# A change to a kernel

A Trainium2 kernel in raw Bass. Each change is traced through the code before it is run; then its result is given, and at the end why.

## The inputs

From the reference program:

~~~python
D_MODEL = 1024
BATCH = 1
SEQ = 256
DEPTH = 2
BRANCH_W = D_MODEL // 2
N_BRANCH = 3
SB_HDIM = 64
SB_HEADS = BRANCH_W // SB_HDIM
SB_QBLOCK = 128
MB_HDIM = 64
MB_HEADS = BRANCH_W // MB_HDIM
MB_BLOCK = 256
MB_TOPK = 3
MB_QCHUNK = 16
ROPE_THETA = 500000.0
ROPE_DIM = MB_HDIM // 4
ML_HEADS = 4
ML_HDIM = BRANCH_W // ML_HEADS
ML_CHUNK = 64
CONV_W = 4
N_GROUPS = 4
EXPERTS_PER_GROUP = 8
N_EXPERTS = N_GROUPS * EXPERTS_PER_GROUP
EXPERT_TOPK = 2
D_EXPERT = D_MODEL // 4
RMS_EPS = 1e-6
P_IN = 10 * BRANCH_W + 2 * ML_HEADS + N_BRANCH * D_MODEL
kernel_name = "hybrid_sb_moba_mlstm_hmoe"
_drawn_inputs = setup_inputs
def setup_inputs(seed: int = 0) -> dict:
    key = jax.random.key(seed)
    ks = jax.random.split(key, 20)
    def nrm(k, shape, scale):
        return jax.random.normal(k, shape, jnp.float32) * scale
    x = nrm(ks[0], (BATCH, SEQ, D_MODEL), 1.0)
    start = jax.random.randint(ks[1], (BATCH,), 0, 4096, dtype=jnp.int32)
    positions = (start[:, None] + jnp.arange(SEQ, dtype=jnp.int32)[None, :]).astype(jnp.int32)
    norm1_g = 1.0 + nrm(ks[2], (DEPTH, D_MODEL), 0.02)
    w_in = nrm(ks[3], (DEPTH, D_MODEL, P_IN), D_MODEL ** -0.5)
    qn_g = 1.0 + nrm(ks[4], (DEPTH, MB_HDIM), 0.02)
    kn_g = 1.0 + nrm(ks[5], (DEPTH, MB_HDIM), 0.02)
    conv_w = nrm(ks[6], (DEPTH, CONV_W, 2 * BRANCH_W), CONV_W ** -0.5)
    i_bias = nrm(ks[7], (DEPTH, ML_HEADS), 0.1)
    f_bias = jnp.linspace(3.0, 6.0, ML_HEADS, dtype=jnp.float32)[None, :] + nrm(ks[8], (DEPTH, ML_HEADS), 0.1)
    ml_gate_b = jnp.concatenate([i_bias, f_bias], axis=-1)
    w_branch = nrm(ks[9], (DEPTH, N_BRANCH, BRANCH_W, D_MODEL), BRANCH_W ** -0.5)
    w_out = nrm(ks[10], (DEPTH, D_MODEL, D_MODEL), D_MODEL ** -0.5)
    norm2_g = 1.0 + nrm(ks[11], (DEPTH, D_MODEL), 0.02)
    w_rg = nrm(ks[12], (DEPTH, D_MODEL, N_GROUPS), D_MODEL ** -0.5)
    b_rg = nrm(ks[13], (DEPTH, N_GROUPS), 0.01)
    w_re = nrm(ks[14], (DEPTH, D_MODEL, N_EXPERTS), D_MODEL ** -0.5)
    b_re = nrm(ks[15], (DEPTH, N_EXPERTS), 0.01)
    w1 = nrm(ks[16], (DEPTH, N_EXPERTS, D_MODEL, D_EXPERT), D_MODEL ** -0.5)
    w3 = nrm(ks[17], (DEPTH, N_EXPERTS, D_MODEL, D_EXPERT), D_MODEL ** -0.5)
    w2 = nrm(ks[18], (DEPTH, N_EXPERTS, D_EXPERT, D_MODEL), D_EXPERT ** -0.5)
    return {"x": x, "positions": positions, "norm1_g": norm1_g, "w_in": w_in,
            "qn_g": qn_g, "kn_g": kn_g, "conv_w": conv_w, "ml_gate_b": ml_gate_b,
            "w_branch": w_branch, "w_out": w_out, "norm2_g": norm2_g,
            "w_rg": w_rg, "b_rg": b_rg, "w_re": w_re, "b_re": b_re,
            "w1": w1, "w3": w3, "w2": w2}
def setup_inputs(seed=0):
    import zlib
    import numpy as np
    out = dict(_drawn_inputs(seed))
    spreads = {}
    factors = {'qn_g': 3.537, 'kn_g': 6.375, 'b_rg': 8.0, 'b_re': 6.714}
    for name, (base, spread) in spreads.items():
        noise = np.random.default_rng([zlib.crc32(name.encode()), seed]).standard_normal(out[name].shape)
        drawn = base * np.exp(spread * noise) if base else spread * noise
        out[name] = jnp.asarray(drawn.astype(out[name].dtype))
    for name, factor in factors.items():
        out[name] = (out[name] * factor).astype(out[name].dtype)
    return out
~~~

## The kernel

This version passes the check below. Parts that the changes do not touch are left out, as marked.

~~~python
from contextlib import ExitStack
import numpy as np
import concourse.bass as bass
from concourse import mybir
ALU = mybir.AluOpType
ACT = mybir.ActivationFunctionType
AX = mybir.AxisListType
F32 = mybir.dt.float32
F32R = mybir.dt.float32r
BF16 = mybir.dt.bfloat16
I32 = mybir.dt.int32
U32 = mybir.dt.uint32
P = 128
SEQ, D = 256, 1024
DEPTH = 2
NT = SEQ // P
NK = D // P
W = D // 2
# ... lines 19 to 27 left out
NG, NE, FE = 4, 32, D // 4
# ... lines 29 to 33 left out
SLOTS = 32
MAX_ROUNDS = SEQ // SLOTS
BATCH = 8
HALF = BATCH // 2
BATCHES = NE // BATCH
PAIRS = NE // 2
# ... lines 40 to 45 left out
TILES = P // SLOTS
# ... lines 47 to 50 left out
CHUNKS += [(f"g{i}", COL_GATE + i * CHUNK) for i in range(3 * D // CHUNK)]
INDEX = {name: i for i, (name, _) in enumerate(CHUNKS)}
BIG = [(n, c) for n, c in CHUNKS if n != "if"]
STREAM = [("in", c) for _, c in BIG] + [("branch", b) for b in range(3)] + [("out", n) for n in range(2)]
PLACE = {n: i for i, (n, _) in enumerate(BIG)}
# ... lines 56 to 92 left out
    def sb(self, name, shape, dt=F32):
        tile = self.nc.alloc_sbuf_tensor_at(name, shape, dt, offset=self.at)
        self.at += -(-int(np.prod(shape[1:])) * (2 if dt == BF16 else 4) // 32) * 32
        assert self.at <= self.end, (name, self.at, self.end)
        return tile
# ... lines 98 to 103 left out
def tensors(nc, ctx):
# ... lines 105 to 111 left out
    sb = whole.sb
    once_x = whole.again().sb("unit_over_x", [P, UNIT])
    t.x = sb("x_res", [P, NT, D])
# ... lines 115 to 118 left out
    t.fold, t.index, t.index_i = sb("fold", [P, SLOTS]), sb("index", [P, NE]), sb("index_i", [P, NE], I32)
    t.fold_two = sb("fold_two_matrices", [P, 2 * SLOTS])
    t.slot_no = sb("slot_no", [P, SLOTS])
# ... lines 122 to 137 left out
    sb = one.again().sb
    t.mbqk = sb("mb_qk", [P, 2, NT, W])
    t.sbk, t.sbv = sb("sb_kT", [P, NC, SEQ]), sb("sb_v", [P, NT, W])
    t.pre = sb("ml_pre_mb_qkT", [P, 2 * NC * (SEQ + 3)])
    t.mlqk = sb("ml_qk", [P, 2 * NC, SEQ])
    t.sbq = sb("sb_qT", [P, NC, SEQ])
    t.tri_strict = one.again().sb("tri_strict", [P, P])
    one_b = one.again()
    sb = one_b.sb
    units_one = sb("units_over_attention", [P, 4, UNIT])
    t.act1, t.u = sb("silu_h1", [P, 2, SLOTS]), sb("h3_weighted", [P, 2, SLOTS])
    t.lg = sb("logits", [P, NT, NR])
    t.gmax, t.gsum, t.gkmin = (sb(n, [P, NT]) for n in ("group_max", "group_sum", "group_key_min"))
    t.gexp, t.ohg, t.keyg = (sb(n, [P, NT, NG]) for n in ("group_exp", "group_pick", "group_key"))
    t.er, t.w1, t.w2 = (sb(n, [P, NT, NG]) for n in ("max_ratio", "first_w", "second_w"))
    t.oh1, t.oh2 = (sb(n, [P, NT, NE]) for n in ("first_pick", "second_pick"))
    t.tops, t.top_at = sb("top_logits", [P, NT, NG, EPG]), sb("top_places", [P, NT, NG, EPG], U32)
    t.A = sb("assigned", [P, NT, NE], BF16)
    t.most = sb("most_tokens", [P, 2])
    two = whole.part(73728)
    r = two.again()
    t.aT = [r.sb(f"xnT_{n}", [P, NK, SEQ], F32R) for n in ("high", "low")]
    branches = r.sb("branchT_parts", [P, 3, 2, NC, SEQ], F32R)
    t.brT = [branches[:, :, part] for part in range(2)]
    gates_at = r.at
    t.gates = r.sb("gates", [P, NC + 3 * NK, SEQ])
# ... lines 164 to 170 stand in the diff
    XT1 = r.sb("XT1", [P, NK, BATCH * SLOTS])
    t.wif, t.ifT = r.again().sb("w_if", [P, NK, SLOTS]), Region(nc, r.at + 1024, two.end).sb("if_by_feature", [P, SEQ])
    units_gate = r.sb("unit_over_gates", [P, UNIT])
# ... lines 174 to 180 stand in the diff
    t.xn_hi, t.xn_lo = ([first, second] for first, second in zip(xn_first, xn_second))
    units_split = split_buffers.sb("units_over_splits", [P, 6, UNIT])
    one_, split_ = ([b[:, i, :] for i in range(n)] for b, n in ((units_one, 4), (units_split, 6)))
    t.once = [once_y[:, :], once_XT1[:, :], once_selT[:, :], once_x[:, :]]
    t.ring = [one_[0], one_[2], one_[1], one_[3], units_branch[:, 0, :], units_branch[:, 1, :], t.ring_a[:, 2, :],
              units_gate[:, :], t.ring_a[:, 3, :], units_branch[:, 2, :], t.ring_a[:, 0, :], t.ring_a[:, 1, :]]
    t.ring += [split_[i] for i in (0, 3, 1, 4, 2, 5)]
    t.ring_a_at, t.split_at = [10, 11, 6, 8], 12
    three = whole.again()
    r = three.again()
    t.slot_i = r.sb("slot_no_i", [P, SLOTS], I32)
    t.trineg, t.negones = (r.sb(n, [P, P]) for n in ("trineg", "negones"))
    sb = three.again().sb
    t.ta, t.tb, t.tw = sb("attn_a", [P, 4, 384]), sb("attn_b", [P, 4, 384]), sb("attn_w", [P, 4, 384])
    r = three.again()
    t.softplus_hi, _, t.softplus_lo = (r.sb(n, [P, 4, 384], F32R) for n in ("softplus_high", "softplus_r", "softplus_low"))
    t.convw, t.convr = sb("conv_w", [P, 4 * 2 * NC]), sb("conv_rows", [4 * 2 * NC, P])
    sb = spare.sb
    t.qkg = sb("qk_gain", [P, 2, HD])
    t.mlb = sb("ml_bias", [P, 2 * ML_HEADS])
    t.hss, t.hrs = sb("head_sq", [P, 2, NT * HEADS]), sb("head_rstd", [P, 2, NT * HEADS])
    t.r4 = sb("rot_tmp", [P, 4, NT, HEADS, ROT])
    t.mxb, t.nmx, t.sums, t.rsum = (sb(n, [P, 4, 2]) for n in ("row_max", "neg_max", "row_sum", "inv_sum"))
    t.iff, t.lf, t.lft, t.Fc, t.av = (sb(n, [P, NT, ML_HEADS * k]) for n, k in
                                      (("if_pre", 2), ("log_f", 1), ("log_f_tmp", 1), ("F_cum", 1), ("a_row", 1)))
    t.flo, t.den, t.dneg = (sb(n, [P, 4, 2]) for n in ("floor", "den", "den_neg"))
    r = three.again()
    sb = r.sb
    t.xT = three.again().sb("xT_router", [P, NK, SEQ])
    t.XT = [sb("XT0", [P, NK, BATCH * SLOTS]), XT1]
    sel_at = r.at
    t.sel, t.selw = sb("select", [P, NT, HALF, 2, 2 * SLOTS], F32R), sb("select_weighted", [P, NT, BATCH, SLOTS])
    t.xg = [Region(nc, at, three.end).sb(f"x_grouped_{n}", [P, D]) for n, at in (("first", sel_at), ("second", r.at))]
    t.cw = [sb(f"slot_weight{i}", [P, BATCH * SLOTS]) for i in range(2)]
    t.h = sb("h", [P, FE])
    t.hid = [sb(f"hid{i}", [P, 2, 2, SLOTS]) for i in range(2)]
    t.ps_a = ctx.enter_context(nc.psum_tensor("ps_a", [P, 4, 512], F32))
    t.ps_b = ctx.enter_context(nc.psum_tensor("ps_b", [P, 4, 512], F32))
    t.mixer_sems, t.expert_sems, t.lasting_sems = (Sems(nc, ctx) for _ in range(3))
# ... lines 220 to 225 left out
def mixer_unit(sp, t, d, l, u, sem):
# ... lines 227 to 230 left out
    elif kind == "branch":
# ... lines 232 to 243 left out
def setup(nc, t, d):
# ... lines 245 to 250 left out
        for tt in range(NT):
# ... lines 252 to 257 left out
    def run_gpsimd(pool):
# ... lines 259 to 263 left out
        nc.gpsimd.iota(t.slot_i[:, :], pattern=[[1, SLOTS]], base=1, channel_multiplier=0).then_inc(constants, 1)
# ... lines 265 to 274 left out
    def run_tensor(pe):
        pe.wait_ge(constants, 1)
        for _ in range(16):
            nc.tensor.matmul(t.ps_a[:, 0, 0:P], t.ones[:, :], t.ones[:, :], start=True, stop=True)
        pe.wait_ge(constants, MASKED)
    def run_scalar(act):
        ch = Chain(act, ach)
        nc.scalar.preload_act_table_set(EXP_LN)
        for tt in range(NT):
# ... lines 284 to 288 left out
        ch.after(nc.scalar.activation(t.rs[:, :], t.msum[:, :], ACT.Ln, bias=t.eps[:, :], scale=1.0 / D))
        nc.scalar.activation(t.rs[:, :], t.rs[:, :], ACT.Exp, scale=-0.5).then_inc(rs_ready, 1)
        act.wait_ge(rs_ready, 1)
        for tt in range(NT):
            nc.scalar.activation(t.xs[:, tt, CHUNK:], t.x[:, tt, CHUNK:], ACT.Copy,
# ... lines 294 to 303 left out
        for tt in range(NT):
# ... lines 305 to 327 left out
        ch.after(v.scalar_tensor_tensor(out=t.ang[:, :, :], in0=t.turn[:, :, :], scalar=-c,
                                        in1=t.ang[:, :, :], op0=ALU.mult, op1=ALU.add))
    ch.after(v.tensor_scalar(t.turn[:, :, :], t.ang[:, :, :], np.pi / 2, -two_pi, ALU.is_gt, ALU.mult))
    ch.after(v.scalar_tensor_tensor(out=t.turn[:, :, :], in0=t.ang[:, :, :], scalar=np.pi / 2,
                                    in1=t.turn[:, :, :], op0=ALU.add, op1=ALU.add))
# ... lines 333 to 335 left out
def layer(nc, t, d, l):
    S = t.mixer_sems
# ... lines 338 to 340 left out
    mlpre = t.pre[:, :].rearrange("p (c n) -> p c n", n=SEQ + 3)
    mbqkT = t.pre[:, 0:2 * NC * SEQ].rearrange("p (q c n) -> p q c n", q=2, c=NC)
# ... lines 343 to 348 left out
    smalls, xn_split = S("small_loads"), S("xn_split")
    xT_done = S("xT_done")
    slot_in = [S(f"weights_in{i}") for i in range(MIX_RING)]
    hi_ready, lo_ready, part_used = S("high_ready"), S("low_ready"), S("part_used")
    begun, if_done, proj_copied, out_hi, xhi, merged_hi, merged_lo = (S(n) for n in (
        "first_high_and_zeros", "if_done", "proj_copied", "branch_high", "xn_high", "merged_high", "merged_low"))
    sb_split = S("sb_softplus_split")
    cw_t, cw_ready = S("convw_transposed"), S("convw_ready")
    conv_done, silu_done = S("conv_done"), S("silu_done")
    sb_z, sb_ln, sb_sp, sb_spm, sb_c, sb_w, sb_wm, sb_o, sb_e = (S(n) for n in (
        "sb_scores", "sb_log1p", "sb_softplus", "sb_softplus_masked", "sb_exponent", "sb_w",
        "sb_w_masked", "sb_out", "sb_out_copied"))
    mb_sq, mb_ss, mb_rs, mb_rot, mb_t, mb_tc = (S(n) for n in (
        "mb_squares", "mb_sums", "mb_rstd", "mb_rotated", "mb_transposed", "mb_T_copied"))
    mb_s, mb_m, mb_exp, mb_p, mb_pt, mb_w, mb_o, mb_e = (S(n) for n in (
        "mb_scores", "mb_max", "mb_exp", "mb_probs", "mb_probsT", "mb_probsT_copied", "mb_out", "mb_out_copied"))
    if_b, if_sp, lf_r, f_done, f_ready, abc, abc_used, d_ready, w_ready, fl_in, fl_ready = (S(n) for n in (
        "if_biased", "if_softplus", "log_f_ready", "F_done", "a_diag_ready", "a_rows", "a_rows_used", "d_ready",
        "w_ready", "floor_in", "floor_ready"))
    ml_s, ml_p, ml_pt, ml_w, ml_o, ml_e, sig = (S(n) for n in (
        "ml_scores", "ml_probs", "ml_probsT", "ml_probsT_copied", "ml_out", "ml_out_ready", "gates_ready"))
    merged, xm_added, ml_prod = S("merged"), S("x_mixed"), S("ml_product")
    ang_ready, trig_ready = S("angles_ready"), S("trig_ready")
    dch, ach = S("dve_chain"), S("act_chain")
    router_in, wr_ready = S("router_loads"), S("router_scaled")
    out_parts, if_T = S("out_parts"), S("if_T_copied")
    xg_ready = [S("x_grouped_first"), S("x_grouped_second")]
    x_tr, xT_act, xT_dve = S("x_transposed"), S("xT_by_scalar"), S("xT_by_vector")
    sq_done, msum_ready, rs_ready = S("sum_sq_done"), S("sum_sq_both"), S("rstd_ready")
    logits_done, exps_in, exps_done, picked, counted = (S(n) for n in (
        "logits_done", "exps_in", "exps_done", "picked", "counted"))
    S = t.expert_sems
    xn_hi_done, xn_lo_done, rounds_ready = S("xn_high_done"), S("xn_low_done"), S("rounds_ready")
    unit_in = [S(f"unit_in{i}") for i in range(len(t.once) + len(t.ring))]
    unit_used = S("unit_used")
    sel_ready, selw_ready = S("select_ready"), S("weighted_ready")
# ... lines 385 to 392 stand in the diff
    round_over, stored = S("round_over"), S("stored")
# ... lines 394 to 400 stand in the diff
    logits = [psA[:, tt, 0:NR] for tt in range(NT)]
    counts, most_of = psA[:, 3, :], psA[:, 2, 0:NE]
    SMALLS = 8
    ROUTER = 6
    order, used, steps = [], [], []
    banks, gathers = 0, 0
    h_used = []
    def hidden(e):
        steps.append(("hidden", (e, len(order))))
        for kind in ("w1", "w3"):
            order.append((kind, e))
            used.append((used[-1] if used else 0) + GROUPS)
    def hidden_T(e):
        nonlocal banks
        steps.append(("hT", (e, banks)))
        banks += 1
        h_used.append(banks)
    def outputs(p):
        steps.append(("y", (p, len(order))))
        order.extend((("w2", 2 * p), ("w2", 2 * p + 1)))
        used.extend(2 * [used[-1] + TILES])
    selecting = []
    def gather():
        nonlocal banks, gathers
        n, i = gathers // len(STEPS) + 1, gathers % len(STEPS)
# ... lines 426 to 434 left out
    for p in range(PAIRS):
        last = p == PAIRS - 1
# ... lines 437 to 463 left out
    outputs(PAIRS - 1)
    steps.append(("scatter", PAIRS - 1))
# ... lines 466 to 470 left out
    y_used = [used[n] for what, arg in steps if what == "y" for n in arg[1:]]
# ... lines 472 to 489 left out
    def of_hidden(w):
        return ps_x[:, 0:4 * SLOTS].rearrange("p (j w s) -> p w j s", j=2, w=2)[:, w]
# ... lines 492 to 495 left out
    def run_sync(sp):
# ... lines 497 to 500 left out
        def units_ahead(u):
# ... lines 502 to 505 left out
            elif u == 35:
                sp.wait_ge(mb_s, 2)
                load_unit(sp, ring_units[1])
            elif u == 37:
# ... lines 510 to 512 left out
            elif u == 38:
# ... lines 514 to 517 left out
            elif u == MIX_UNITS - 1:
# ... lines 519 to 574 left out
        with sp.Fori(0, rounds) as r:
            for i in range(RING, len(ring_units)):
                sp.wait_ge(unit_used, used[ring_units[i - RING]])
                load_unit(sp, ring_units[i])
            with sp.If(r + 1 < rounds):
                if not last_layer:
                    mixer_begins(sp, l + 1)
                sp.wait_ge(round_over, 3)
# ... lines 583 to 588 left out
        if not last_layer:
            mixer_begins(sp, l + 1)
            load_gain1(sp, t, d, l + 1)
            for u in range(MIX_RING):
                for at in (t.ring_a_at[u], t.split_at)[:1 if u else 2]:
                    sp.wait_ge(unit_used, max(c for n, c in enumerate(used) if place_of(n) == ONCE + at))
                mixer_unit(sp, t, d, l + 1, u, t.ahead[u])
        else:
            for tt in range(NT):
                for n in range(2):
                    c = slice(n * CHUNK, (n + 1) * CHUNK)
                    sp.wait_ge(x_out, 2 * tt + n + 1)
# ... lines 601 to 631 left out
    def run_tensor(pe):
        mm, tr = nc.tensor.matmul, nc.tensor.transpose
# ... lines 634 to 636 left out
        for b in range(4):
            if b == 2:
                pe.wait_ge(next_chain, 1 + NT)
            for k in (2 * b, 2 * b + 1):
                for tt in range(NT):
                    o = (k % 2) * SEQ + tt * P
# ... lines 643 to 658 left out
        def by_feature(i, pair, xT, q, rows):
            hi, lo = part(i)
            for k in range(2):
# ... lines 662 to 664 left out
                for s in range(4):
                    dst = pair[:, s // 2, (s % 2) * SEQ:(s % 2 + 1) * SEQ]
                    wh, wl = (w[:, k, s * P:(s + 1) * P] for w in (hi, lo))
                    xh, xl = (x[:, row, :] for x in xT)
                    mm(dst, wh, xh, start=row == 0 and s % 2 == 0, stop=False, skip_group_check=True)
                    mm(dst, wh, xl, start=False, stop=False, skip_group_check=True)
                    last = mm(dst, wl, xh, start=False, stop=row == rows - 1, skip_group_check=True)
            last.then_inc(part_used, 1)
        def project(name, parts=range(PARTS)):
            i = INDEX[name]
            pair = psP[:, 2 * (i % 2):2 * (i % 2) + 2, :]
            if i >= 2:
                pe.wait_ge(proj_copied, i - 1)
            if name == "if":
                for i in range(2):
                    for part in range(2):
                        for c in range(TILES):
                            ins = mm(pair[c * SLOTS:(c + 1) * SLOTS, 0, 0:SEQ], t.wif[:, 2 * c + i, :],
                                     aT[part][:, 2 * c + i, :].bitcast(F32), start=i == 0 and part == 0,
                                     stop=i == 1 and part == 1, skip_group_check=True)
# ... lines 685 to 692 left out
        def if_fold():
            pe.wait_ge(if_T, 1)
            pair = psP[:, 2 * (INDEX["if"] % 2):2 * (INDEX["if"] % 2) + 2, :]
            for tt in range(NT):
                ins = mm(pair[:, 1, tt * 2 * ML_HEADS:(tt + 1) * 2 * ML_HEADS], t.ifT[:, tt * P:(tt + 1) * P],
                         t.fold[:, 0:2 * ML_HEADS], start=tt == 0, stop=True, skip_group_check=True)
# ... lines 699 to 701 left out
        def sb_scores(g):
# ... lines 703 to 707 left out
            for hh in range(4):
                o, c = head(4 * g + hh)
                mm(psA[:, hh, 0:256], sbk[o:o + HD, c, 0:P], sbq[o:o + HD, c, :], start=True, stop=True)
                last = mm(psA[:, hh, 256:384], sbk[o:o + HD, c, P:], sbq[o:o + HD, c, P:], start=False, stop=True,
                          skip_group_check=True)
            last.then_inc(sb_z, 1)
        def sb_cumsum(g):
            pe.wait_ge(sb_split, 2 * (g + 1))
            for hh in range(4):
                for b in (t.softplus_hi, t.softplus_lo):
                    mm(psA[:, hh, 0:256], t.trineg_r[:, :], b[:, hh, 0:256], start=False, stop=True,
                       skip_group_check=True)
                    mm(psA[:, hh, P:256], t.negones_r[:, :], b[:, hh, 256:384], start=False, stop=True,
                       skip_group_check=True)
                    last = mm(psA[:, hh, 256:384], t.trineg_r[:, :], b[:, hh, 256:384], start=False, stop=True,
                              skip_group_check=True)
            last.then_inc(sb_c, 1)
        def weigh_values(g, v, done):
            for hh in range(4):
                h = 4 * g + hh
                o, _ = head(h)
                dst = psA[o:o + HD, hh - hh % 2, :]
                mm(dst[:, 0:256], v[:, 0, h * HD:(h + 1) * HD], tw[:, hh, 0:256], start=True, stop=True,
                   skip_group_check=True)
                last = mm(dst[:, P:256], v[:, 1, h * HD:(h + 1) * HD], tw[:, hh, 256:384], start=False, stop=True,
                          skip_group_check=True)
# ... lines 734 to 738 left out
        def mb_transposes():
            pe.wait_ge(mb_rot, 2)
            pe.wait_ge(abc_used, 1)
            for q in range(2):
                for c in range(NC):
                    for tt in range(NT):
                        o = (c % 2) * SEQ + tt * P
# ... lines 746 to 767 left out
        def ml_cumsum():
            pe.wait_ge(lf_r, 1)
            pe.wait_ge(sb_e, 2)
            mm(psA[:, 0, 0:4], t.tri[:, :], lf[:, 0, :], start=True, stop=True, skip_group_check=True)
            mm(psA[:, 0, 4:8], t.tri[:, :], lf[:, 1, :], start=False, stop=True, skip_group_check=True)
            mm(psA[:, 0, 4:8], t.ones[:, :], lf[:, 0, :], start=False, stop=True,
               skip_group_check=True).then_inc(f_done, 1)
# ... lines 775 to 787 left out
        def ml_out():
            pe.wait_ge(ml_w, 1)
            pe.wait_ge(proj_copied, INDEX["mlv"] + 1)
            for c in range(NC):
                mm(psA[:, c, 0:256], mlv[:, 0, c * P:(c + 1) * P], tw[:, c, 0:256], start=True, stop=False,
                   skip_group_check=True)
                last = mm(psA[:, c, P:256], mlv[:, 1, c * P:(c + 1) * P], tw[:, c, 256:384], start=False,
                          stop=True, skip_group_check=True)
            last.then_inc(ml_o, 1)
        npj = [len(CHUNKS)]
        def take_pair():
# ... lines 799 to 804 left out
            return psP[:, 2 * (n % 2):2 * (n % 2) + 2, :]
# ... lines 806 to 841 left out
        def out_tile(q):
            return out_part(pair[:, 0, :], 0, q, slice(0, CHUNK))
        def third_quarter(q):
            return out_part(pair[:, 1, 0:256], 1, q, slice(0, 256))
        def last_quarter(q):
            return out_part(psP[:, 3, 0:256], 1, q, slice(256, CHUNK))
# ... lines 848 to 851 left out
        def idle_work(count):
            for _ in range(count):
                mm(ps_y[:, 0:P], t.ident[:, :], t.ones[:, :], start=True, stop=True)
# ... lines 855 to 857 left out
        for b in range(2):
            for k in (2 * b, 2 * b + 1):
                for tt in range(NT):
                    o = (k % 2) * SEQ + tt * P
# ... lines 862 to 870 left out
        for tt in range(NT):
# ... lines 872 to 896 left out
        def x_to_sums(tt, n2):
            return mm(psP[:, 2 * tt + n2, :], t.ident[:, :], t.x[:, tt, n2 * CHUNK:(n2 + 1) * CHUNK], start=True,
                      stop=False, skip_group_check=True)
# ... lines 900 to 902 left out
        mm(counts[:, 0:2 * NE], t.tri_bf[:, :], t.A[:, :, :].rearrange("p t e -> p (t e)"), start=True, stop=True,
           skip_group_check=True)
        mm(counts[:, NE:2 * NE], t.ones_bf[:, :], t.A[:, 0, :], start=False, stop=True,
           skip_group_check=True).then_inc(counted, 1)
        for tt in range(NT):
# ... lines 908 to 910 left out
        def rows(bank, q):
            for i in range(2):
                k = 2 * q + i
                for tt in range(NT):
                    for part in (t.xn_hi, t.xn_lo):
                        last = mm(bank[:, i * 256:(i + 1) * 256], part[tt][:, k * P:(k + 1) * P],
                                  t.sel[:, tt, :, 0, :], start=tt == 0 and part is t.xn_hi,
                                  stop=tt == NT - 1 and part is t.xn_lo)
# ... lines 919 to 924 left out
        def select_T(bank, q):
            for j in range(2):
                for tt in range(NT):
                    o = j * SEQ + tt * P
# ... lines 929 to 931 left out
        def first_rows():
            for tt in range(NT):
                pe.wait_ge(sel_ready, tt + 1)
                pe.wait_ge(xn_hi_done, tt + 1)
                for k in range(NK):
                    if tt == 0 and k == NK // 2:
                        pe.wait_ge(counts_read, 1)
                    features = slice(k * P, (k + 1) * P)
                    mm(first_bank(k), t.xn_hi[tt][:, features], t.sel[:, tt, :, 0, :], start=tt == 0 and k % 2 == 0,
                       stop=False, skip_group_check=True)
                    if k == 0:
                        pe.wait_ge(xn_lo_done, tt + 1)
                    last = mm(first_bank(k), t.xn_lo[tt][:, features], t.sel[:, tt, :, 0, :], start=False,
                              stop=tt == NT - 1, skip_group_check=True)
                    if tt == NT - 1 and k % 2:
                        last.then_inc(rows_given, 1)
        def hidden(e, n):
            if e:
                pe.wait_ge(h_copied, e)
            else:
                pe.wait_ge(rows_act, 3)
                pe.wait_ge(rows_dve, 1)
            slots = slice(e % BATCH * SLOTS, (e % BATCH + 1) * SLOTS)
            xT = t.XT[e // BATCH % 2]
            units = [unit_buf(n + w).rearrange("p (k n) -> p k n", k=NK) for w in range(2)]
            arrived(pe, n)
            if e == NE - 1:
                idle_work(5)
            arrived(pe, n + 1)
            rows_each = NK // GROUPS
            for i in range(rows_each):
                for w in range(2):
                    for g in range(GROUPS):
                        c, k = GROUPS * w + g, rows_each * g + i
                        ins = mm(ps_h[c * SLOTS:(c + 1) * SLOTS, :], xT[:, k, slots], units[w][:, k, :],
                                 start=i == 0, stop=i == rows_each - 1, skip_group_check=True)
                        if i == rows_each - 1:
                            ins.then_inc(unit_used, 1)
        def outputs(p, n):
            if p == PAIRS - 2:
                idle_work(11)
            arrived(pe, n)
# ... lines 974 to 980 stand in the diff
                for n2 in range(2):
                    for e in range(2):
                        c = 2 * n2 + e
                        w2 = unit_buf(n + e)[:, j * D + n2 * 512:j * D + (n2 + 1) * 512]
                        ins = mm(ps_y[c * SLOTS:(c + 1) * SLOTS, :], t.hid[p % 2][:, e, j, :], w2, start=j == 0,
                                 stop=j == 1, skip_group_check=True)
                        if j == 1:
                            ins.then_inc(unit_used, 1)
        first_rows()
        pe.wait_ge(rounds_ready, 1)
        rounds = pe.value_load(t.rounds[0:1, 0:1], min_val=1, max_val=MAX_ROUNDS)
        with pe.Fori(0, rounds) as r:
            for what, arg in steps:
                if what == "hidden":
                    hidden(*arg)
                elif what == "y":
                    outputs(*arg)
                elif what == "first":
                    bank = first_step_bank(arg)
                    if arg == 0:
                        pe.wait_ge(selw_ready, NT)
                    else:
                        pe.wait_ge(sel_ready, 2 * NT)
                        pe.wait_ge(first_taken, 1)
                    (select_T(bank, arg - 1) if arg else slot_weights(bank)).then_inc(first_given, 1)
                elif what == "gather":
                    n, i, uses = arg
                    kind, k = STEPS[i]
                    if uses:
                        pe.wait_ge(taken, uses)
                    if kind == "rows":
                        pe.wait_ge(sel_ready, 2 * NT * n + NT)
                        last = rows(ps_x, k)
                    elif kind == "weights":
                        pe.wait_ge(selw_ready, NT * (n + 1))
                        last = slot_weights(ps_x)
                    else:
                        pe.wait_ge(sel_ready, 2 * NT * (n + 1))
                        last = select_T(ps_x, k)
# ... lines 1020 to 1038 stand in the diff
                    e, uses = arg
                    pe.wait_ge(h_copied, e + 1)
                    if uses:
                        pe.wait_ge(taken, uses)
                    for j in range(2):
                        o = 2 * j * SLOTS
                        last = mm(ps_x[:, o:o + 2 * SLOTS], t.h[:, j:FE:2], t.fold_two[:, :], start=True, stop=True)
                    last.then_inc(given, 1)
            with pe.If(r + 1 < rounds):
                pe.wait_ge(s_last, 4)
                pe.sem_inc(round_over, 1)
                pe.wait_ge(go_pe, 1)
                pe.sem_clear(go_pe)
                first_rows()
        if not last_layer:
            idle_work(20)
    def run_scalar(act):
        ch = Chain(act, ach)
        A = nc.scalar.activation
        splits = [1]
        def split(count):
            for _ in range(count):
                i = splits[0]
                splits[0] += 1
                if i >= MIX_PARTS:
                    return
# ... lines 1065 to 1071 left out
                A(mix_buf(whi, i), mix_raw(i), ACT.Copy).then_inc(hi_ready, 1)
        def x_high(b):
            act.wait_ge(t.gain_in, 16 * (l + 1))
            act.wait_ge(xT_done, b + 1)
            for k in (2 * b, 2 * b + 1):
                A(aT[0][:, k, :], psA[:, b, (k % 2) * SEQ:(k % 2 + 1) * SEQ], ACT.Copy,
# ... lines 1078 to 1081 left out
        def out_high(b, g, ready):
            act.wait_ge(ready, g + 1)
            A(brT[0][:, b, 2 * g:2 * g + 2, :], psA[:, 0:3:2, 0:256], ACT.Copy).then_inc(out_hi, 1)
        dest = {"sbq": (sbq, 1.0 / 8), "sbk": (sbk, 1.0), "sbv": (sbv, 1.0), "mbv": (mbv, 1.0), "mlv": (mlv, 1.0)}
        def copy(name):
# ... lines 1087 to 1091 left out
            src = psP[:, 2 * (i % 2):2 * (i % 2) + 2, :]
# ... lines 1093 to 1095 left out
            elif name in dest:
# ... lines 1097 to 1099 left out
            elif name in ("mbq", "mbk"):
                dst = mbqk[:, int(name == "mbk"), :, :]
            elif name in ("mlq", "mlk"):
                o = NC * int(name == "mlk")
                dst = mlpre[:, o:o + NC, 3:]
                src = src.rearrange("p b (c n) -> p (b c) n", n=SEQ)
            else:
                o = 0 if name == "mlo" else NC + 4 * int(name[1:])
                dst = gates[:, o:o + 4, :]
                src = src.rearrange("p b (c n) -> p (b c) n", n=SEQ)
            A(dst, src, ACT.Copy, scale=scale).then_inc(proj_copied, 1)
# ... lines 1111 to 1115 left out
        def sb_high(g):
            act.wait_ge(sb_spm, 2 * (g + 1))
            A(t.softplus_hi[:, :, :], tb[:, :, :], ACT.Copy).then_inc(sb_split, 1)
# ... lines 1119 to 1130 left out
        def mb_copyT():
            act.wait_ge(mb_t, 1)
            for q, s in ((0, 1.0 / 8), (1, 1.0)):
                A(mbqkT[:, q, :, :], psA[:, 2 * q:2 * q + 2, :].rearrange("p b (c n) -> p (b c) n", n=SEQ),
                  ACT.Copy, scale=s).then_inc(mb_tc, 1)
# ... lines 1136 to 1141 left out
        def copy_w(src_done, count, done):
            act.wait_ge(src_done, count)
            A(tw[:, :, :], psA[:, :, 0:384], ACT.Copy).then_inc(done, 1)
# ... lines 1145 to 1154 left out
        A(convw[:, :], psA[:, 0, 0:32], ACT.Copy).then_inc(cw_ready, 1)
        act.wait_ge(if_done, TILES)
        A(t.ifT[:, :], psP[:, 2 * (INDEX["if"] % 2), 0:SEQ], ACT.Copy).then_inc(if_T, 1)
# ... lines 1158 to 1188 left out
        A(brT[0][:, 2], tb[:, :, 0:256], ACT.Copy).then_inc(out_hi, 1)
        split(2); sigmoid(NC + 2 * NK, NC + 3 * NK, "g5")
        nc.scalar.preload_act_table_set(EXP_LN)
        for half in range(2):
            split(2)
            act.wait_ge(merged, 5 + half)
            A(aT[0][:, 4 * half:4 * half + 4, :], gates[:, NC + 4 * half:NC + 4 * half + 4, :],
              ACT.Copy).then_inc(merged_hi, 1)
        split(8)
        def rstd(tt, summed, done):
            act.wait_ge(summed, tt + 1)
            r = t.rs[:, tt:tt + 1]
            ch.after(A(r, t.msum[:, tt:tt + 1], ACT.Ln, bias=t.eps[:, :], scale=1.0 / D))
# ... lines 1202 to 1207 left out
        halves = [slice(n * CHUNK, (n + 1) * CHUNK) for n in range(2)]
# ... lines 1209 to 1212 left out
        for tt in range(NT):
            square(tt, t.x[:, tt, halves[0]], CHUNK, 0, sq_done, tt)
        for b in range(2):
            act.wait_ge(x_tr, b + 1)
            A(t.xT[:, 2 * b:2 * b + 2, :], psA[:, b, :].rearrange("p (k n) -> p k n", k=2),
              ACT.Copy).then_inc(xT_act, 1)
        A(grouped(t.xg[1][:, :])[:, :, 0:P // 2], t.x[:, 1, 0:CHUNK].rearrange("p (q k) -> p k q", k=NK),
          ACT.Copy).then_inc(xg_ready[1], 1)
        def x_normalised(tt, parts):
            act.wait_ge(rs_ready, tt + 1)
            act.wait_ge(xg_ready[tt], parts)
            A(t.xn_hi[tt][:, :], t.xg[tt][:, :], ACT.Copy, scale=t.rs[:, tt:tt + 1]).then_inc(xn_hi_done, 1)
# ... lines 1225 to 1232 left out
        A(t.xT[:, 4:6, P:], psA[:, 3, 0:256].rearrange("p (k n) -> p k n", k=2), ACT.Copy).then_inc(xT_act, 1)
# ... lines 1234 to 1243 left out
        def first_rows():
            for k in range(6):
                act.wait_ge(rows_given, k // 2 + 1)
                ins = A(t.XT[0][:, k, :], first_bank(k), ACT.Copy, scale=t.g2K[:, k:k + 1])
# ... lines 1248 to 1252 left out
        with act.Fori(0, rounds) as r:
            for what, arg in steps:
                if what == "hidden":
                    e, n = arg
                    act.wait_ge(unit_used, used[n + 1])
                    if e:
                        act.wait_ge(given, h_used[e - 1])
                    A(t.h[:, :], ps_h, ACT.Copy).then_inc(h_copied, 1)
                elif what == "first":
                    act.wait_ge(first_given, arg + 1)
                    if arg == 0:
                        A(t.cw[0][:, :], first_step_bank(0)[:, 0:256], ACT.Copy).then_inc(first_taken, 1)
                elif what == "first_selT":
                    for q in range(2):
                        A(t.selT[0][:, 2 * q:2 * q + 2, :], first_step_bank(1 + q).rearrange("p (q n) -> p q n", n=SEQ),
                          ACT.Copy).then_inc(first_taken, 1)
                elif what == "gather":
                    n, i, uses = arg
                    kind, k = STEPS[i]
                    buf = n % 2
                    act.wait_ge(given, uses + 1)
                    if kind == "rows":
                        for i in range(2):
                            row = 2 * k + i
                            ins = A(t.XT[buf][:, row, :], ps_x[:, i * 256:(i + 1) * 256], ACT.Copy,
                                    scale=t.g2K[:, row:row + 1])
                    elif kind == "weights":
                        ins = A(t.cw[buf][:, :], ps_x[:, 0:256], ACT.Copy)
                    else:
                        ins = A(t.selT[buf][:, 2 * k:2 * k + 2, :], ps_x.rearrange("p (q n) -> p q n", n=SEQ),
                                ACT.Copy)
                    ins.then_inc(taken, 1)
                elif what == "hT":
                    e, uses = arg
                    act.wait_ge(given, uses + 1)
                    if e:
                        act.wait_ge(hid_ready, e)
                    A(t.act1[:, :, :], of_hidden(0), ACT.Silu).then_inc(silu_h, 1)
                elif what == "y":
                    p, n = arg
# ... lines 1293 to 1299 stand in the diff
                act.wait_ge(go_act, 1)
                act.sem_clear(go_act)
                first_rows()
        if not last_layer:
            nc.scalar.preload_act_table_set(EXP_LN)
            for tt in range(NT):
                for n in range(2):
                    act.wait_ge(x_out, 2 * tt + n + 1)
                    if n + tt < 2:
                        square(tt, t.x[:, tt, halves[n]], CHUNK, n, esq_done, 2 * tt + n)
            act.wait_ge(esum_ready, NT)
            Chain(act, next_chain).after(A(t.rs[:, :], t.msum[:, :], ACT.Ln, bias=t.eps[:, :], scale=1.0 / D))
            A(t.rs[:, :], t.rs[:, :], ACT.Exp, scale=-0.5).then_inc(next_rs, 1)
            act.wait_ge(next_rs, 1)
            mixer_begins(act, l + 1)
            for tt in range(NT):
                A(xs[:, tt, CHUNK:], t.x[:, tt, CHUNK:], ACT.Copy, scale=t.rs[:, tt:tt + 1]).then_inc(next_chain, 1)
    def run_vector(dve):
        ch = Chain(dve, dch)
        v = nc.vector
        splits = [0]
        def split(count):
            for _ in range(count):
                i = splits[0]
                splits[0] += 1
# ... lines 1325 to 1327 left out
                v.tensor_tensor(mix_buf(wlo, i), mix_raw(i), mix_buf(whi, i).bitcast(F32),
                                ALU.subtract).then_inc(lo_ready, 1)
        def x_low(b):
            for k in (2 * b, 2 * b + 1):
                dve.wait_ge(xhi, 2 * b + 2)
                v.scalar_tensor_tensor(out=aT[1][:, k, :], in0=psA[:, b, (k % 2) * SEQ:(k % 2 + 1) * SEQ],
                                       scalar=t.gain1[:, k:k + 1], in1=aT[0][:, k, :].bitcast(F32),
                                       op0=ALU.mult, op1=ALU.subtract).then_inc(xn_split, 1)
# ... lines 1336 to 1345 left out
        def sb_low(g):
            dve.wait_ge(sb_split, 2 * g + 1)
            v.tensor_tensor(t.softplus_lo[:, :, :], tb[:, :, :], t.softplus_hi[:, :, :].bitcast(F32),
                            ALU.subtract).then_inc(sb_split, 1)
        def out_low(b, g, done):
            dve.wait_ge(out_hi, 2 * b + g + 1)
            o = slice(2 * g, 2 * g + 2)
            v.tensor_tensor(brT[1][:, b, o, :], psA[:, 0:3:2, 0:256], brT[0][:, b, o, :].bitcast(F32),
                            ALU.subtract).then_inc(done, 1)
        def conv(q):
# ... lines 1356 to 1358 left out
            for j in range(4):
                for c in range(q * NC, q * NC + NC):
                    w = convw[:, 8 * j + c:8 * j + c + 1]
                    src = mlpre[:, c, j:j + SEQ]
# ... lines 1363 to 1370 left out
        def mb_norm(q):
# ... lines 1372 to 1381 left out
            v.tensor_tensor(x1, r4[:, 0], r4[:, 1], ALU.subtract)
# ... lines 1383 to 1412 left out
        def log_f():
            dve.wait_ge(if_sp, 1)
            v.scalar_tensor_tensor(out=lf[:, :, :], in0=iff[:, :, 4:8], scalar=0.0, in1=lft[:, :, :],
                                   op0=ALU.min, op1=ALU.subtract).then_inc(lf_r, 1)
        def a_diag():
            dve.wait_ge(f_done, 1)
            ch.after(v.tensor_copy(Fc[:, :, :], psA[:, 0, 0:8].rearrange("p (t h) -> p t h", t=NT)))
            ch.after(v.tensor_tensor(av[:, :, :], iff[:, :, 0:4], Fc[:, :, :], ALU.subtract))
# ... lines 1421 to 1463 left out
        def merge(b, half):
# ... lines 1465 to 1468 left out
            ps = psP[:, 2 * (i % 2):2 * (i % 2) + 2, :].rearrange("p b (c n) -> p (b c) n", n=SEQ)
# ... lines 1470 to 1480 left out
        ch.after(v.scalar_tensor_tensor(out=ta[:, :, :], in0=psA[:, :, 0:384], scalar=float(ML_HD) ** -0.5,
                                        in1=ta[:, :, :], op0=ALU.mult, op1=ALU.mult))
# ... lines 1483 to 1495 left out
        v.tensor_tensor(brT[1][:, 2], tb[:, :, 0:256], brT[0][:, 2].bitcast(F32), ALU.subtract).then_inc(ml_e, 1)
        split(2); merge(1, 1)
        for half in range(2):
            split(1); merge(2, half); split(1)
            dve.wait_ge(merged_hi, half + 1)
            o = slice(4 * half, 4 * half + 4)
            v.tensor_tensor(aT[1][:, o, :], gates[:, NC + 4 * half:NC + 4 * half + 4, :],
                            aT[0][:, o, :].bitcast(F32), ALU.subtract).then_inc(merged_lo, 1)
        split(8)
        out = [psP[:, 2 * (i % 2):2 * (i % 2) + 2, :] for i in (len(CHUNKS) + 6, len(CHUNKS) + 7)]
# ... lines 1506 to 1516 left out
        def low(tt):
            dve.wait_ge(xn_hi_done, tt + 1)
            v.scalar_tensor_tensor(out=t.xn_lo[tt][:, :], in0=t.xg[tt][:, :], scalar=t.rs[:, tt:tt + 1],
                                   in1=t.xn_hi[tt][:, :].bitcast(F32), op0=ALU.mult,
                                   op1=ALU.subtract).then_inc(xn_lo_done, 1)
# ... lines 1522 to 1536 left out
        third, last = slice(CHUNK, CHUNK + 256), slice(CHUNK + 256, D)
        group_x(0, slice(0, CHUNK), 1)
        experts_begin(dve)
        dve.wait_ge(out_parts, 1)
        add_out(0, out[1][:, 0, :], slice(CHUNK, D))
        group_x(0, slice(CHUNK, D), 2)
# ... lines 1543 to 1552 left out
        add_out(1, psP[:, 3, 0:256], last)
# ... lines 1554 to 1562 left out
        oh1, oh2, A = (b[:, :, :].rearrange(four, g=NG) for b in (t.oh1, t.oh2, t.A))
# ... lines 1564 to 1583 left out
        v.tensor_tensor(t.gexp[:, :, :], groups, bc(t.gmax[:, :], 2, NG), ALU.subtract).then_inc(exps_in, 1)
        v.tensor_tensor(t.er[:, :, :], t.tops[:, :, :, 1], t.tops[:, :, :, 0], ALU.subtract).then_inc(exps_in, 1)
        dve.wait_ge(picked, 1)
        dve.wait_ge(counted, 1)
        ch.after(v.scalar_tensor_tensor(out=t.place[:, :, :], in0=counts[:, 0:2 * NE].rearrange(
            "p (t e) -> p t e", t=NT), scalar=1.0, in1=t.A[:, :, :], op0=ALU.add, op1=ALU.mult))
        def select(n, again):
            ex = slice(n * BATCH, (n + 1) * BATCH)
            for tt in range(NT):
                v.tensor_tensor(t.sel[:, tt, :, again, :].rearrange("p q (e s) -> p q e s", e=2),
                                bc(bc(t.slot_no[:, :], 1, 2), 1, HALF),
                                bc(t.place[:, tt, ex].rearrange("p (q e) -> p q e", e=2), 3, SLOTS),
                                ALU.is_equal).then_inc(sel_ready, 1)
        def weigh(n, chain):
            ex = slice(n * BATCH, (n + 1) * BATCH)
            dve.wait_ge(sel_ready, 2 * NT * (n + 1))
            for tt in range(NT):
                v.tensor_tensor(t.selw[:, tt].rearrange("p (q e) s -> p q e s", e=2),
                                t.sel[:, tt, :, 0, :].bitcast(F32).rearrange("p q (e s) -> p q e s", e=2),
                                bc(t.comb[:, tt, ex].rearrange("p (q e) -> p q e", e=2), 3, SLOTS),
                                ALU.mult).then_inc(selw_ready, 1)
            chain.after(v.tensor_scalar(t.place[:, :, ex], t.place[:, :, ex], -float(SLOTS), None, ALU.add))
# ... lines 1606 to 1617 left out
        ch.after(v.tensor_scalar(t.most[:, 1:2], t.most[:, 0:1], SLOTS / 2 - 0.5, 1.0 / SLOTS, ALU.add, ALU.mult))
# ... lines 1619 to 1632 left out
        select(0, 1)
        weigh(0, Chain(dve, again_chain))
        rounds = dve.value_load(t.rounds[0:1, 0:1], min_val=1, max_val=MAX_ROUNDS)
        rch = Chain(dve, round_chain)
        with dve.Fori(0, rounds) as r:
            for what, arg in steps:
                if what == "selection":
                    n, piece, uses = arg
                    if piece == 0:
                        dve.wait_ge(*((given, uses) if uses else (first_given, 3)))
                    if piece < 2:
                        select(n, piece)
                    else:
                        weigh(n, rch)
                elif what == "hT":
                    e, uses = arg
                    p = e // 2
                    dve.wait_ge(silu_h, e + 1)
                    if e == 0:
                        dve.wait_ge(first_taken, 1)
                    cw = t.cw[e // BATCH % 2][:, e % BATCH * SLOTS:(e % BATCH + 1) * SLOTS]
                    v.tensor_tensor(t.u[:, :, :], of_hidden(1), bc(cw, 1, 2), ALU.mult).then_inc(taken, 1)
                    dve.wait_ge(taken, uses + 1)
                    if p >= 2:
                        dve.wait_ge(unit_used, y_used[p - 2])
# ... lines 1658 to 1667 stand in the diff
                dve.wait_ge(go_dve, 1)
                dve.sem_clear(go_dve)
                select(0, 0)
                select(0, 1)
                first_rows()
                weigh(0, Chain(dve, again_chain))
        def sums_to_x(tt, n):
            dve.wait_ge(s_last, 2 * tt + n + 1)
            v.tensor_copy(t.x[:, tt, n * CHUNK:(n + 1) * CHUNK], psP[:, 2 * tt + n, :]).then_inc(x_out, 1)
        for tt in range(NT):
            for n in range(2):
                sums_to_x(tt, n)
        if not last_layer:
            last = Chain(dve, again_chain)
            last.n = 1
            dve.wait_ge(x_out, 4)
            last.after(v.scalar_tensor_tensor(
                out=t.squares[:, :], in0=t.x[:, 1, CHUNK:], scalar=1.0, in1=t.x[:, 1, CHUNK:], op0=ALU.mult,
                op1=ALU.mult, accum_out=t.sq[:, 1, 1:2]))
            sum_squares(0, esq_done, 3, esum_ready)
            sum_squares(1, esq_done, 3, esum_ready)
            mixer_begins(dve, l + 1)
            dve.wait_ge(next_rs, 1)
            for tt in range(NT):
                v.tensor_scalar(xs[:, tt, 0:CHUNK], t.x[:, tt, 0:CHUNK], t.rs[:, tt:tt + 1], None,
                                ALU.mult).then_inc(xs_ready, 1)
    return run_sync, run_gpsimd, run_tensor, run_scalar, run_vector
def build_program(nc, d):
    with ExitStack() as ctx:
        t = tensors(nc, ctx)
        stages = [setup(nc, t, d)] + [layer(nc, t, d, l) for l in range(DEPTH)]
        with nc.Block(no_gpsimd_drain=True) as block:
            @block.sync
            def _(sp):
                for run_sync, _, _, _, _ in stages:
                    run_sync(sp)
            @block.gpsimd
            def _(pool):
                for _, run_gpsimd, _, _, _ in stages:
                    run_gpsimd(pool)
            @block.tensor
            def _(pe):
                for _, _, run_tensor, _, _ in stages:
                    run_tensor(pe)
            @block.scalar
            def _(act):
                for _, _, _, run_scalar, _ in stages:
                    run_scalar(act)
            @block.vector
            def _(dve):
                for _, _, _, _, run_vector in stages:
# ... lines 1719 to 1725 left out
def kernel(**inputs):
# ... lines 1727 to 1740 left out
    d.out = nc.dram_tensor("out_0_dram", (1, SEQ, D), _mybir.dt.float32, kind="ExternalOutput").ap()
# ... lines 1742 to 1744 left out
~~~

## The check

Each version is built for the chip and then run in the instruction-level simulator with its race detector on. The run must end, and the outputs must be finite and agree with the reference within bounds. A version can fail by a data race, a semaphore race, a deadlock, NaN or inf, wrong values, a read of memory that it has not written, or a refusal by the build. The simulator fills memory that was never written with NaN and refuses most reads of bytes that still belong to an earlier tile. The race detector takes semaphore waits and drains, with what follows from them, as order. Queue order serves between TensorE's matmuls and transposes, except in the row-tile case below; on another engine it does not order a compute instruction's write after an earlier compute instruction's read, whatever the distance. It also counts as data races, when nothing orders them, two engines on one PSUM bank and 32-partition quadrant, reads included; two matmuls from different row tiles of one tiling mode into one bank and quadrant; and two Pool instructions in which different Q7 cores both read or both write the same 16 partitions, the cores being counted from each operand's start partition. A wait on an engine's compute instruction covers its earlier compute instructions. Most reads of SBUF or PSUM bytes last written under another tensor's name are refused, padding included.

## Change 1, to the kernel above

~~~diff
--- before.py
+++ after.py
@@ -164,7 +164,7 @@
     r = two.again()
     xn_second = [r.sb(f"xn_second_{n}", [P, D], F32R) for n in ("hi", "lo")]
     once_selT = r.again().sb("unit_over_selectT", [P, UNIT])
-    t.selT = [r.sb(f"selectT{i}", [P, HALF, SEQ], F32R) for i in range(2)]
+    t.selT = [r.sb(f"selectT{i}", [P, HALF, SEQ]) for i in range(2)]
     units_branch = r.sb("units_over_branches", [P, 3, UNIT])
     xn_first = [r.sb("xn_first_hi", [P, D], F32R)]
     once_XT1 = r.again().sb("unit_over_XT1", [P, UNIT])
@@ -174,7 +174,7 @@
     t.xs = r.again().sb("scaled_x", [P, NT, D])
     once_y = r.again().sb("unit_over_y", [P, UNIT])
     y_at = r.part(2 * 4 * D)
-    t.yhi, t.ylo = (y_at.sb(n, [P, D // 2], F32R) for n in ("y_hi", "y_lo"))
+    t.y = y_at.sb("y", [P, D // 2])
     t.squares = y_at.sb("last_squares", [P, D // 2])
     spare = r.again()
     xn_first.append(r.sb("xn_first_lo", [P, D], F32R))
@@ -385,8 +385,8 @@
     rows_given, rows_act, rows_dve = S("first_rows_given"), S("first_rows_act"), S("first_rows_dve")
     first_given, first_taken, given, taken = S("first_given"), S("first_taken"), S("bank_given"), S("bank_taken")
     h_copied, silu_h, hid_ready = S("h_copied"), S("silu_h_done"), S("hid_ready")
-    yhi_done, ylo_done, s_done, s_last, x_out = (S(n) for n in (
-        "y_high_done", "y_low_done", "scattered", "last_scattered", "x_out"))
+    y_copied, s_done, s_last, x_out = (S(n) for n in (
+        "y_copied", "scattered", "last_scattered", "x_out"))
     x_in_sums, counts_read = S("x_in_sums"), S("counts_read")
     esq_done, esum_ready, next_rs = S("next_sum_sq"), S("next_sum_sq_both"), S("next_rstd")
     xs_ready, next_chain = S("next_x_scaled"), S("next_act_chain")
@@ -394,7 +394,7 @@
     round_chain, again_chain = S("round_dve_chain"), S("again_dve_chain")
     go_pe, go_act, go_dve = S("go_on_pe"), S("go_on_act"), S("go_on_dve")
     of_a_round = [unit_used, sel_ready, selw_ready, rows_given, rows_act, rows_dve, first_given, first_taken,
-                  given, taken, h_copied, silu_h, hid_ready, yhi_done, ylo_done, s_done, s_last, round_over,
+                  given, taken, h_copied, silu_h, hid_ready, y_copied, s_done, s_last, round_over,
                   round_chain, again_chain, *unit_in]
     psP, psA = t.ps_a, t.ps_b
     ps_h, ps_x, ps_y = t.ps_b[:, 0, 0:FE], t.ps_b[:, 1, :], t.ps_b[:, 2, :]
@@ -974,7 +974,7 @@
             arrived(pe, n + 1)
             pe.wait_ge(hid_ready, 2 * p + 2)
             if p:
-                pe.wait_ge(ylo_done, p)
+                pe.wait_ge(y_copied, p)
             else:
                 pe.wait_ge(first_taken, 3)
             for j in range(2):
@@ -1020,19 +1020,15 @@
                     last.then_inc(given, 1)
                 elif what == "scatter":
                     p = arg
-                    pe.wait_ge(yhi_done, p + 1)
+                    pe.wait_ge(y_copied, p + 1)
                     for tt in range(NT):
-                        for y in (t.yhi, t.ylo):
-                            if y is t.ylo and tt == 0:
-                                pe.wait_ge(ylo_done, p + 1)
-                            for n2 in range(2):
-                                rows_of = slice(n2 * 2 * SLOTS, (n2 + 1) * 2 * SLOTS)
-                                last = mm(psP[:, 2 * tt + n2, :],
-                                          t.selT[p // HALF % 2][rows_of, p % HALF, tt * P:(tt + 1) * P],
-                                          y[rows_of, :], start=False, stop=p == PAIRS - 1 and y is t.ylo,
-                                          skip_group_check=True)
-                                if p == PAIRS - 1 and y is t.ylo:
-                                    last.then_inc(s_last, 1)
+                        for n2 in range(2):
+                            rows_of = slice(n2 * 2 * SLOTS, (n2 + 1) * 2 * SLOTS)
+                            last = mm(psP[:, 2 * tt + n2, :],
+                                      t.selT[p // HALF % 2][rows_of, p % HALF, tt * P:(tt + 1) * P],
+                                      t.y[rows_of, :], start=False, stop=p == PAIRS - 1, skip_group_check=True)
+                            if p == PAIRS - 1:
+                                last.then_inc(s_last, 1)
                     if p < PAIRS - 1:
                         last.then_inc(s_done, 1)
                 elif what == "hT":
@@ -1293,7 +1289,7 @@
                     act.wait_ge(unit_used, used[n])
                     if p:
                         act.wait_ge(s_done, p)
-                    A(t.yhi[:, :], ps_y, ACT.Copy).then_inc(yhi_done, 1)
+                    A(t.y[:, :], ps_y, ACT.Copy).then_inc(y_copied, 1)
             with act.If(r + 1 < rounds):
                 act.wait_ge(s_last, 4)
                 act.sem_inc(round_over, 1)
@@ -1658,10 +1654,6 @@
                     v.tensor_tensor(t.hid[p % 2][:, e % 2], t.u[:, :, :], t.act1[:, :, :],
                                     ALU.mult).then_inc(hid_ready, 1)
                     dve.wait_ge(hid_ready, e + 1)
-                elif what == "y":
-                    p, _ = arg
-                    dve.wait_ge(yhi_done, p + 1)
-                    v.tensor_tensor(t.ylo[:, :], ps_y, t.yhi[:, :].bitcast(F32), ALU.subtract).then_inc(ylo_done, 1)
             rch.until(rch.n)
             with dve.If(r + 1 < rounds):
                 dve.sem_inc(round_over, 1)
~~~

### Trace

1. The hunks in order.
- H1: `t.selT` goes from F32R to F32, shape [P, HALF, SEQ] unchanged.
- H2: `t.yhi`, `t.ylo` (F32R, [P, 512]) become one F32 `t.y`; `t.squares` moves inside `y_at`.
- H3, H4: `yhi_done`, `ylo_done` become `y_copied`, also in `of_a_round`.
- H5: PE `outputs` waits on `y_copied >= p` before writing `ps_y` (ps_b bank 2).
- H6: the scatter is 4 fp32 matmuls into `psP` banks 0 to 3 instead of 8 float32r ones; `s_last`, `s_done`.
- H7: ACT copies `ps_y` to `t.y`, increments `y_copied`.
- H8: the DVE "y" block goes, with its wait on `yhi_done`.

2. Space. `sb` counts 4 bytes for F32 and F32R, so each `selT` stays 4 × 256 × 4 = 4096 bytes and later offsets hold. `y_at` is a part of 8192 bytes. Before: 2048 × 3 = 6144. Now `y` is at 0..2047, `squares` at 2048..4095. `squares` lies on the old `ylo` bytes, inside `once_y`. Its DVE write follows `dve.wait_ge(x_out, 4)`, which follows `s_last >= 4`, the last PE matmuls of the round. The ACT `square` calls after the loop wait on `x_out >= 1`, behind `s_last >= 1`, which covers every earlier PE read of a unit. The bodies of `square` are left out.

3. Is `ps_y` overwritten while read? ACT is now its only reader. `outputs(1)` waits `y_copied >= 1`, given by the copy of pair 0; `outputs(15)` waits for 15, the copy of pair 14. Pair 0 waits `first_taken >= 3`. ACT's read waits `unit_used >= used[n]`, and `used.extend(2 * [used[-1] + TILES])` counts all 4 increments of `outputs`. Both directions are ordered.

4. `t.y`. The write for pair p waits `s_done >= p`, incremented by the last scatter matmul of pair p−1, so p = 1 needs 1 and p = 15 needs 15 (pairs 0..14 give 15). The scatter waits `y_copied >= p + 1`. All 128 partitions × 512 columns are written under the name `y` before the first read. The first write over `once_y` sits behind the same `unit_used` wait as the `yhi` write it replaces, on bytes 0..2047. In a second round ACT has passed `act.wait_ge(s_last, 4)`.

5. Counts. Pair 15 increments `s_last` at (tt, n2) = (0,0), (0,1), (1,0), (1,1): 4, with value `2 * tt + n + 1` for bank `2 * tt + n`, as `sums_to_x` expects. `y_copied` reaches 16 per round and is in `of_a_round`. No wait is left on a removed semaphore in the printed lines.

6. Waits lost with H8. DVE no longer observes `yhi_done`. Its `t.hid` write has `unit_used >= y_used[p - 2]`; `t.act1` has `silu_h`; `select` has `given`/`first_given`. At the round's end the clear follows `sp.wait_ge(round_over, 3)`, and PE and ACT increment only after `s_last >= 4`, which follows the last `y_copied` wait. After the loop DVE waits on `s_last`, which carries ACT's last copy. PE lost `ylo_done`, which covered DVE's earlier work; DVE's read of `ps_x` is still covered by `pe.wait_ge(taken, uses)` and `t.hid` by `hid_ready >= 2 * p + 2`.

7. Operands. `selT` is written by ACT Copy from PSUM as F32 and read as F32 stationary, 64 partitions × 128; `t.y[rows_of]` is F32 moving, 64 × 512; output is one bank of 512 fp32. Both operands have the same dtype and start partition (0 or 64). Values: the stationary is a 0/1 selection and y is kept in full fp32, so the sum equals hi + lo. Accumulation: `start=False` onto banks opened by `x_to_sums` with `start=True`; `stop` has no effect on the bits.

8. Row tiles in the scatter. `rows_of` is 0:64 for n2 = 0 and 64:128 for n2 = 1. The Trainium skill, "TensorE: Matmul & The Clock Gate", states that the row tile follows the operands' start partition, so these are tile (0) and tile (64). Order: bank 0 tile 0, bank 1 tile 64, bank 2 tile 0, bank 3 tile 64. Each bank always gets the same row tile in every pair, so the rule on two row tiles of one mode in one bank is not met. The last writes to these banks before the round loop come from `x_to_sums`, full 128 rows, another tiling mode, with many PE waits between.

9. Does queue order "except across row tiles" undo an order that a single increment carries? `s_done` sits on the last matmul (tile 64) and must also cover the tile 0 reads of `t.y[0:64]`. The check states that a wait on an engine's compute instruction covers its earlier compute instructions, and the same skill page states that matmuls complete in program order. So ACT's `s_done >= p` covers all four.

10. Does the change from F32R to F32 alter the tiling mode? The Trainium skill, "PSUM — Partial Sum Buffer", notes that float32r forces the full column group; with M = 128 the output spans all four quadrants in either dtype. The K = 64 row split is the same as before. Neighbours on PE write `ps_h`, `ps_x`, `ps_y` (ps_b), never ps_a inside the loop, as far as printed.

11. `selT` reuse. ACT rewrites `selT[buf]` in a "gather" step after `given >= uses + 1`, incremented by a PE `select_T` issued in `steps` order; it covers every scatter issued earlier. The step order (lines 426 to 463) is left out and unchanged; the scatters stay at the same places in it, and PE's `given` covers them as whole steps.

12. Reads under another name. `selT` keeps its names; the first write is "first_selT", which covers q = 0..3 of `selT[0]` and increments `first_taken` to 3 before `outputs(0)`, which precedes scatter 0. Later uses of bytes 4096..6143, once `squares`, go through `t.xs`, `t.gates` and `once_y`, each filled under its own name, `once_y` by its own DMA in lines left out.

13. Deadlock. PE `outputs(p)` needs ACT's copy p−1, which needs `unit_used` from `outputs(p−1)` and `s_done >= p−1` from scatter p−2. The former `ylo_done >= p` needed `yhi_done >= p`, the same increment now named `y_copied`, so every remaining wait is met no later than before; no cycle is added.

14. Weighing. No race, count error or unwritten read came out of steps 2 to 13. The riskiest new access is ACT's write of `t.y` against the scatter's reads from two row tiles, closed by `act.wait_ge(s_done, p)`; next is the PE overwrite of `ps_y`, closed by `pe.wait_ge(y_copied, p)`. What remains is a builder refusal of the fp32 row-tiled matmul or an unprinted use of a removed name, neither shown by the printed lines. The version should pass.

Verdict before the run: it passes the check (chance of passing: 85 in 100).

### Result

The version passed the check. It also gave the right result on a Trainium2 chip.

## Why change 1 passed

A near version failed with a data race:

~~~text
PsumBankConflict: PSUM bank conflict (core 0): Activation READ(ps_b) and the earlier DVE READ(ps_b) both use PSUM bank 6, partitions 0-31, and nothing orders them: the earlier instruction is DVE instruction #316 and engine Activation is only synchronized with DVE instructions through #313.
Prior Instruction I-10445 : DVE TensorCopy wait:S[unit_used]>=16 out=[dt.float32@y_133_set+256:[[512, 128], [1, 256]]] in=[dt.float32@ps_b_set+1280:[[2048, 128], [1, 256]]]  update:S[y_by_vector]++1
[cut]
~~~

From that version to this one (the hunks that bear on the fault; 3 others are left out):

~~~diff
--- before.py
+++ after.py
@@ -975,6 +975,5 @@
             pe.wait_ge(hid_ready, 2 * p + 2)
             if p:
-                pe.wait_ge(y_by_act, p)
-                pe.wait_ge(y_by_dve, p)
+                pe.wait_ge(y_copied, p)
             else:
                 pe.wait_ge(first_taken, 3)
@@ -1292,5 +1290,5 @@
                     if p:
                         act.wait_ge(s_done, p)
-                    A(t.y[:, 0:256], ps_y[:, 0:256], ACT.Copy).then_inc(y_by_act, 1)
+                    A(t.y[:, :], ps_y, ACT.Copy).then_inc(y_copied, 1)
             with act.If(r + 1 < rounds):
                 act.wait_ge(s_last, 4)
@@ -1657,10 +1655,4 @@
                                     ALU.mult).then_inc(hid_ready, 1)
                     dve.wait_ge(hid_ready, e + 1)
-                elif what == "y":
-                    p, n = arg
-                    dve.wait_ge(unit_used, used[n])
-                    if p:
-                        dve.wait_ge(s_done, p)
-                    v.tensor_copy(t.y[:, 256:512], ps_y[:, 256:512]).then_inc(y_by_dve, 1)
             rch.until(rch.n)
             with dve.If(r + 1 < rounds):
~~~

The weakest place is the evacuation of `ps_y`, which is `t.ps_b[:, 2, :]`, one whole PSUM bank on 128 partitions. The rule comes from the check and from the Trainium skill, "PSUM — Partial Sum Buffer": two engines may not use one bank and quadrant at once, reads included, even on disjoint columns.

The near version split the copy: ScalarE read `ps_y[:, 0:256]` and VectorE read `ps_y[:, 256:512]`. Both waited on `unit_used` and, from pair 1 on, on `s_done`; neither waited on the other. The message names the VectorE side: a `TensorCopy` from `ps_b_set+1280`, which is 2 × 512 + 256, after `unit_used>=16`, incrementing `y_by_vector`. The Activation read is likely the `y_by_act` copy; its line is cut. Bank 6 is likely this bank counted after the 4 of `ps_a`. The skill page agrees with the message and reports an error status and wrong reads on trn2.

The original kernel also had two readers, but `dve.wait_ge(yhi_done, p + 1)` ordered them.

Here `A(t.y[:, :], ps_y, ACT.Copy).then_inc(y_copied, 1)` is the only printed read through `ps_y` in a round (the bodies of `first_bank` and `first_step_bank` are left out). It follows `act.wait_ge(unit_used, used[n])`, and `pe.wait_ge(y_copied, p)` holds back the next pair's `outputs` matmuls. `act.wait_ge(s_done, p)` keeps `t.y` until the previous scatter has read it.

The trace in hindsight. The forecast was right. Step 3 decided it: "ACT is now its only reader", ordered both ways by `unit_used` and `y_copied`; step 4 closed `t.y`. Steps 2, 11 and 12 rested on left-out lines: the body of `square`, the order of `steps`, the load into `once_y`; step 6 assumed the semaphore clear follows `round_over`. Step 3 is incomplete: `idle_work` also writes `ps_y`, in `outputs(PAIRS - 2)` ahead of the `y_copied` wait and in `hidden(NE - 1)` with no such wait there, so the order of those writes after the copy rests on the left-out order of `steps`. Step 14 ranked the `t.y` write as the riskiest access; the near version shows the bank's readers were the sharper edge. The result settles both doubts of step 14: the build accepts the fp32 row-tiled matmul, and no removed name is used in code that gets built.

To carry over. When a change alters which engines copy a PSUM bank out, list every reader of that bank and quadrant: ScalarE and VectorE need a wait between them even when they read disjoint columns. With a single reader, check that it waits for the matmuls and that the next matmul into the bank waits for it.
